# A change to a kernel

A Trainium2 kernel in raw Bass. Each change is traced through the code before it is run; then its result is given, and at the end why.

## The inputs

From the reference program:

~~~python
D_MODEL = 1024
BATCH = 1
SEQ = 256
DEPTH = 1
DEC_BATCH = 1
DEC_SEQ = 512
PAST_LEN = 128
POOL_WINDOWS = (2, 4, 8, 16)
N_POOL_GROUPS = 4
POOL_GROUP_DIM = D_MODEL // 8
POOL_DIM = N_POOL_GROUPS * POOL_GROUP_DIM
N_ATT_HEADS = 8
ATT_HEAD_DIM = D_MODEL // (2 * N_ATT_HEADS)
ATT_V_DIM = 2 * ATT_HEAD_DIM
ATT_DIM = N_ATT_HEADS * ATT_V_DIM
QKV_DIM = 3 * ATT_DIM
IN_DIM = POOL_DIM + QKV_DIM
ROPE_THETA = 10000.0
Q_BLOCK = 128
N_BRANCHES = 2
PEER_HEADS = 8
PEER_KEYS = 128
PEER_EXPERTS = PEER_KEYS * PEER_KEYS
PEER_TOPK = 16
PEER_KEY_DIM = 128
PEER_HALF = PEER_KEY_DIM // 2
TOKEN_CHUNK = 128
NORM_EPS = 1e-6
kernel_name = "hybrid_pool_diffattn_peer_encoder"
_drawn_inputs = setup_inputs
def setup_inputs(seed: int = 0) -> dict:
    key = jax.random.key(seed)
    ks = jax.random.split(key, 32)
    f32 = jnp.float32
    nrm = lambda k, shape, s: jax.random.normal(k, shape, dtype=f32) * s
    L, D = DEPTH, D_MODEL
    return {
        "x_prompt": nrm(ks[0], (BATCH, SEQ, D), 1.0),
        "x_sample": nrm(ks[1], (DEC_BATCH, DEC_SEQ, D), 1.0),
        "c_prompt": nrm(ks[2], (BATCH, D), 1.0),
        "c_sample": nrm(ks[3], (DEC_BATCH, D), 1.0),
        "w_ada": nrm(ks[4], (L, D, 6 * D), D ** -0.5),
        "b_ada": nrm(ks[5], (L, 6 * D), 0.02),
        "g_norm1": 1.0 + nrm(ks[6], (L, D), 0.02),
        "w_in": nrm(ks[7], (L, D, IN_DIM), D ** -0.5),
        "pool_w": nrm(ks[8], (L, N_POOL_GROUPS, POOL_GROUP_DIM, POOL_GROUP_DIM), POOL_GROUP_DIM ** -0.5),
        "pool_scale": 1.0 + nrm(ks[9], (L, POOL_DIM), 0.1),
        "w_pool_out": nrm(ks[10], (L, POOL_DIM, D), POOL_DIM ** -0.5),
        "lam_q1": nrm(ks[11], (L, ATT_HEAD_DIM), 0.1),
        "lam_k1": nrm(ks[12], (L, ATT_HEAD_DIM), 0.1),
        "lam_q2": nrm(ks[13], (L, ATT_HEAD_DIM), 0.1),
        "lam_k2": nrm(ks[14], (L, ATT_HEAD_DIM), 0.1),
        "g_sub": 1.0 + nrm(ks[15], (L, ATT_V_DIM), 0.02),
        "w_att_out": nrm(ks[16], (L, ATT_DIM, D), ATT_DIM ** -0.5),
        "w_gate": nrm(ks[17], (L, D, N_BRANCHES * D), D ** -0.5),
        "b_gate": nrm(ks[18], (L, N_BRANCHES * D), 0.02),
        "w_out": nrm(ks[19], (L, D, D), D ** -0.5),
        "g_norm2": 1.0 + nrm(ks[20], (L, D), 0.02),
        "w_peer_q": nrm(ks[21], (L, D, PEER_HEADS * PEER_KEY_DIM), D ** -0.5),
        "peer_keys": nrm(ks[22], (L, PEER_HEADS, 2, PEER_KEYS, PEER_HALF), PEER_HALF ** -0.5),
        "peer_u": nrm(ks[23], (L, PEER_EXPERTS, D), D ** -0.5),
        "peer_v": nrm(ks[24], (L, PEER_EXPERTS, D), PEER_HEADS ** -0.5),
        "g_final": 1.0 + nrm(ks[25], (D,), 0.02),
    }
def setup_inputs(seed=0):
    import zlib
    import numpy as np
    out = dict(_drawn_inputs(seed))
    spreads = {}
    factors = {'g_norm1': 3.728,
     'lam_k1': 3.525,
     'lam_q2': 3.7,
     'lam_k2': 4.762,
     'g_sub': 15.879,
     'b_gate': 7.79,
     'g_norm2': 9.541,
     'g_final': 7.405}
    for name, (base, spread) in spreads.items():
        noise = np.random.default_rng([zlib.crc32(name.encode()), seed]).standard_normal(out[name].shape)
        drawn = base * np.exp(spread * noise) if base else spread * noise
        out[name] = __import__('jax').numpy.asarray(drawn.astype(out[name].dtype))
    for name, factor in factors.items():
        out[name] = (out[name] * factor).astype(out[name].dtype)
    return out
~~~

## The kernel

This version passes the check below. Parts that the changes do not touch are left out, as marked.

~~~python
from contextlib import ExitStack
import numpy as np
import concourse.bass as bass
from concourse import mybir
F32 = mybir.dt.float32
F32R = mybir.dt.float32r
U32 = mybir.dt.uint32
ALU = mybir.AluOpType
ACT = mybir.ActivationFunctionType
AX = mybir.AxisListType
P = 128
D = 1024
KC = D // P
HEADS = 8
HALF = 64
TOPK = 16
SEQS = (256, 512)
# ... lines 18 to 27 left out
SEARCH_BODIES = 5
CROWDED = 29
# ... lines 30 to 46 left out
C_ID, C_ONE, C_ROT, C_IOTA, C_EDGE, C_N = 0, 128, 256, 384, 512, 512 + 4 * 16
V_G1, V_G2, V_BADA, V_BGATE, V_PSC, V_GSUB, V_LAM, V_N = 0, 8, 16, 64, 80, 84, 85, 85 + 4 * 64
def after(eng, sem, n):
    if isinstance(n, int) and n <= 0:
        return
    eng.wait_ge(sem, n)
def build(nc, consts, params, rope, keys, pool_w, g_final, x_t, weights, c_rows, table, rows_in, outs):
    with ExitStack() as ctx:
        def sb(name, shape, dt=F32):
            return ctx.enter_context(nc.sbuf_tensor(name, shape, dt))
        def sem(name):
            return ctx.enter_context(nc.semaphore(name))
# ... lines 59 to 61 left out
        x1_dram = scratch("x1_scratch", blocks, P, D)
        xg_dram = scratch("xg_scratch", 2, P, D)
        score_dram = scratch("score_scratch", blocks * HEADS, P, 2 * P)
        gt2_dram = scratch("gt2_scratch", 2, P, D)
        gate_dram = scratch("gate_scratch", QUARTERS, P, P, STAGE)
        act_dram = scratch("act_scratch", P, P, SEQS[1])
        cst = sb("cst", [P, C_N])
        ident, ones, rot = cst[:, C_ID:C_ID + P], cst[:, C_ONE:C_ONE + P], cst[:, C_ROT:C_ROT + P]
        iota = cst[:, C_IOTA:C_IOTA + P]
        edge = cst[:, C_EDGE:C_EDGE + 64].rearrange("p (g n) -> p g n", g=4)
        mod = sb("mod", [P, 48, 2])
        scl = sb("scl", [P, 2, 2, KC])
        modsum = sb("modsum", [P, 2, 2])
        small = sb("small", [P, 16])
        gsub = sb("gsub", [P, 1])
        nlam = sb("nlam", [P, 1])
        score_in = sb("score_in", [P, 2, 2, P])
        best, besti, bestf = sb("best", [P, 2, TOPK]), sb("besti", [P, 2, TOPK], U32), sb("bestf", [P, 2, TOPK])
        cand = sb("cand", [P, 2, TOPK, TOPK])
        pair = sb("pair", [P, TOPK])
        jbest, jhalf, jf = sb("jbest", [P, TOPK], U32), sb("jhalf", [P, 2, TOPK], U32), sb("jf", [P, 2, TOPK])
        sel = sb("sel", [P, 3, 2 * P])
        gsum = sb("gsum", [P, 16])
        pick_e, pick_g = sb("pick_e", [P, SLOTS], U32), sb("pick_g", [P, SLOTS])
        fin = sb("fin", [P, 16])
# ... lines 87 to 89 left out
        f_x1b, f_yb = sb("f_x1b", [P, 4, D]), sb("f_yb", [P, 4, D])
        trunk_memory = ExitStack()
        def trunk_sb(name, shape, dt=F32):
            return trunk_memory.enter_context(nc.sbuf_tensor(name, shape, dt))
# ... lines 94 to 138 left out
        qh = lay(2, SMAX)
        place[0] = base_topk + KC * SMAX
        sc = lay(2, 4 * 2 * P)
        x1tok = lay(2, D)
        gt2row = lay(D)
# ... lines 144 to 155 stand in the diff
        hot1, hot2, hot2g = (hot_memory.enter_context(nc.sbuf_tensor(n, [P, 2, 4, P], F32))
                             for n in ("hot1", "hot2", "hot2g"))
        hot_memory.close()
        c_hi, c_lo = sb("c_hi", [P, 2, SMAX], F32R), sb("c_lo", [P, 2, SMAX], F32R)
        def whole(t):
            names = "abcd"[:len(t.shape) - 1]
            return t.rearrange("p %s -> p (%s)" % (" ".join(names), " ".join(names)))
        late = whole(staged[:])[:, 0:5 * D].rearrange("p (x n) -> p x n", x=5)
        f_gf, f_gt2, f_x1a = late[:, 0, :], (late[:, 1, :], late[:, 2, :]), late[:, 3:5, :]
        dot, cf = small[:, 8:12], small[:, 12:16]
        sums, var = fin[:, 0:6], fin[:, 8:14]
        ps = ctx.enter_context(nc.psum_tensor("ps", [P, 8, 512], F32))
# ... lines 168 to 176 left out
        scaled, n_rounded, n_split = sem("scaled"), sem("n_rounded"), sem("n_split")
# ... lines 178 to 193 left out
        x1_turned, x1_copied, x1_stored = sem("x1_turned"), sem("x1_copied"), [sem("x1_stored0"), sem("x1_stored1")]
# ... lines 195 to 202 left out
        shifted, exped, sel_ready, sel_turned, sel_copied, expert_ready = (
            sem("shifted"), sem("exped"), sem("sel_ready"), sem("sel_turned"), sem("sel_copied"), sem("expert_ready"))
        hot1_ready, hot2_ready, hot2g_ready = sem("hot1_ready"), sem("hot2_ready"), sem("hot2g_ready")
        g_done, g_copied = sem("g_done"), sem("g_copied")
        picked = sem("picked")
        gates_stored = [sem("gates_stored0"), sem("gates_stored1")]
        raw_in = [sem("raw_in%d" % i) for i in range(4)]
        hi_ready, lo_ready, tile_done = sem("hi_ready"), sem("lo_ready"), sem("tile_done")
# ... lines 211 to 218 left out
        fin_in, x1b_in, y_ready, y_squared, y_var, y_rstd, y_final, y_stored = (
            sem("fin_in"), sem("x1b_in"), sem("y_ready"), sem("y_squared"), sem("y_var"),
# ... lines 221 to 223 left out
        def all_done(eng):
            n = phases[id(eng)] = phases.get(id(eng), 0) + 1
            eng.drain()
            eng.sem_inc(phase, 1)
# ... lines 228 to 233 left out
        def load_scores(eng, early, s):
            after(eng, score_free, s if early else s + 15)
            u, slot = (s, 0) if early else (s + 16, s % 2)
            eng.dma_start(score_in[:, slot].rearrange("p a n -> p (a n)"),
# ... lines 238 to 249 stand in the diff
            if k < 4 * CROWDED:
                return (k - 4 * SEARCH_BODIES,)
            return tuple(range(96 + 4 * (k - 4 * CROWDED), 100 + 4 * (k - 4 * CROWDED)))
        def search_of(k):
            if k < 4 * SEARCH_BODIES - 2:
                return k // 2, (0, 1) if k % 2 == 0 else (2, 3)
            if k < 4 * SEARCH_BODIES or k // 4 + 4 > 31:
# ... lines 257 to 262 left out
        qbase = [0, HEADS * SEQS[0] // P]
        tbase = [0, SEQS[0] // P]
        @block.sync
        def _(sp):
# ... lines 267 to 272 stand in the diff
                return weights[bass.ds(u, 1)].rearrange("a p n -> (a p) n")
            for u in range(ADA_RING):
                load_unit(weights[u], u)
            for g, S in enumerate(SEQS):
# ... lines 277 to 312 left out
                for tb in range(S // P):
                    sp.wait_ge(x1_copied, tbase[g] + tb + 1)
                    sp.dma_start(x1_dram[tbase[g] + tb], x1tok[:, tb % 2, :]).then_inc(x1_stored[tb % 2], 16)
                if g + 1 < len(SEQS):
                    sp.wait_ge(x1_copied, tbase[g] + S // P)
                    sp.wait_ge(scaled, 2 * KC)
# ... lines 319 to 321 left out
                sp.dma_start(gt2_dram[g], gt2row).then_inc(gt2_stored, 16)
                for h in range(HEADS):
                    sp.wait_ge(keyed_copied, 8 * g + h + 1)
                    dst = score_dram.rearrange("(t h) p n -> h p t n", h=HEADS)[h, :, tbase[g]:tbase[g] + S // P, :]
# ... lines 326 to 333 left out
                        sp.dma_start(xg_dram[x], xg_row[:, x, :]).then_inc(xg_stored, 16)
                for j in range(2):
                    sp.wait_ge(x1_stored[j], 16 * (tbase[g] + S // P) // 2)
                    sp.wait_ge(scores_stored[j], 64 * (g + 1))
# ... lines 338 to 348 stand in the diff
            def load_gates(i, half):
                after(sp, coef_ready, 4 * i - 4)
                src = gate_dram[:, :, bass.ds(4 * i, 4), :]
                sp.dma_start(gate_in[:, half].rearrange("p q j s -> p q (j s)"),
                             src.rearrange("q p j s -> p q (j s)")).then_inc(gate_loaded[half], 16)
            def load_act(i, t):
                after(sp, c_lo_ready, 4 * i + (t - 3))
# ... lines 356 to 363 stand in the diff
                sp.dma_start(x_tok[:, x, :], xg_dram[x]).then_inc(x_in, 16)
            for k in range(P):
                i, t = k // 4, k % 4
                load_tile(k + 4)
                if t == 0 and 0 < i < SEARCH_BODIES:
                    load_scores(sp, False, 2 * i + 1)
                if t == 2 and i < SEARCH_BODIES - 1:
                    load_scores(sp, False, 2 * i + 2)
                if t == 0 and SEARCH_BODIES <= i < 27:
                    load_scores(sp, False, i + 5)
                if k == P - 1:
# ... lines 375 to 391 stand in the diff
                    sp.wait_ge(lo_ready, K - 3)
                    sp.dma_start(raw[:, t, :], table[bass.ds(4 * i + (t + 4), 1), :, D:2 * D].rearrange("a p n -> (a p) n")
                                 ).then_inc(raw_in[t], 16)
                    load_act(i + 1, t)
# ... lines 396 to 406 stand in the diff
                for half in range(2):
                    i = 2 * ii + half
                    for t in range(4):
                        step(i, t, half)
# ... lines 411 to 416 stand in the diff
                sp.wait_ge(y_final, 3 + j)
                sp.dma_start(outs[1][0, j * P:(j + 1) * P, :], f_yb[:, j, :]).then_inc(y_stored, 16)
            sp.wait_ge(y_stored, 96)
        @block.tensor
        def _(pe):
            mm = nc.tensor.matmul
            pe.wait_ge(consts_in, 32)
            for g, S in enumerate(SEQS):
# ... lines 425 to 463 left out
                after(pe, keyed_copied, 8 * g)
# ... lines 465 to 490 left out
                def sum_head(m):
                    pe.wait_ge(o_squared, m + 1)
                    after(pe, o_var, m)
                    mm(ps[:, 6, 0:S], ones, sq[:, 0, 0:S], start=True, stop=True).then_inc(o_summed, 1)
                def head(h, par_, do_proj, do_att):
# ... lines 496 to 500 left out
                    def scores(j):
                        if j == 0:
                            for x in "qk":
                                after(pe, roped[x], hg)
                        after(pe, expd_ready, q0 + j - two)
# ... lines 506 to 513 left out
                    def turn(j):
# ... lines 515 to 517 left out
                        after(pe, turned_copied, q0 + j)
# ... lines 519 to 522 left out
                    def project(x, i, bank, free_sem=None, free_n=0, part=(0, 1)):
                        after(pe, free_sem, free_n)
# ... lines 525 to 676 left out
                pe.wait_ge(x1_copied, tbase[g] + B)
# ... lines 678 to 719 left out
            def score(k, t):
                pe.wait_ge(lo_ready, k + 1)
# ... lines 722 to 727 left out
            def combine(k, t, start=False, stop=False):
                pe.wait_ge(lo_ready, k + (P + 1))
# ... lines 730 to 743 left out
            def gate_step(s, parity, taken):
                pe.wait_ge(sel_copied, taken)
                pe.wait_ge(hot1_ready, s + 1)
                pe.wait_ge(hot2g_ready, s + 1)
# ... lines 748 to 751 left out
                last.then_inc(g_done, 1)
# ... lines 753 to 792 left out
        def _(act):
            A = nc.scalar.activation
            act.wait_ge(consts_in, 32)
            act.wait_ge(c_in, 16)
            for x in range(2):
                A(sigm[:, 4 * x:4 * x + 4], c_row[:, 4 * x:4 * x + 4], ACT.Sigmoid).then_inc(c_sigmoid, 1)
            act.wait_ge(lam_dot, 1)
            A(small[:, 2:4], small[:, 0:2], ACT.Exp).then_inc(lam_exp, 1)
            for g, S in enumerate(SEQS):
                B = S // P
                nsq = 2 * KC * g
                def squares(n0):
                    for c in range(KC):
                        if c >= 2:
                            act.wait_ge(sq_summed, n0 + c - 1)
                        A(sq[:, c % 2, 0:S], hbuf[:, c, 0:S], ACT.Square).then_inc(sq_ready, 1)
# ... lines 809 to 811 left out
                if g == 0:
                    act.wait_ge(var_ready, 1)
                    A(rstd[:, 0:S], rstd[:, 0:S], ACT.Sqrt).then_inc(rstd_ready, 1)
# ... lines 815 to 818 left out
                if g:
                    act.wait_ge(var_ready, 2 * g + 1)
                    A(rstd[:, 0:S], rstd[:, 0:S], ACT.Sqrt).then_inc(rstd_ready, 1)
                def shift(n, dst, c):
                    act.wait_ge(scaled, KC * (2 * g + n) + c + 1)
# ... lines 824 to 826 left out
                def split_weights(j, u, i, later=0):
                    act.wait_ge(unit_in[u % 2], 16 * later + 16 * (u // 2 + 1))
                    o = (u % 2) * UNIT + i * TILE
                    nc.scalar.copy(w_hi[:, j, :], ring[:, o:o + TILE]).then_inc(w_hi_ready, 1)
                if g == 0:
                    for c in range(KC):
                        act.wait_ge(scaled, c + 1)
                        A(n_plain[c], hbuf[:, c, 0:S], ACT.Identity, bias=mod[:, c, 0:1]).then_inc(n_shifted, 1)
# ... lines 835 to 838 left out
                for c in range(4):
                    act.wait_ge(p_done, 4 * g + c + 1)
                    nc.scalar.copy(pbuf[:, c, PAD:PAD + S], ps[:, c % 2, 0:S]).then_inc(p_copied, 1)
# ... lines 842 to 845 left out
                def root_variance(x):
                    half = ovar[:, x * HEADS // 2:(x + 1) * HEADS // 2, 0:S]
                    act.wait_ge(o_var, 8 * g + (x + 1) * HEADS // 2)
                    A(half, half, ACT.Sqrt).then_inc(o_rstd, 1)
# ... lines 850 to 856 left out
                def head(h, par_, do_proj, do_att):
# ... lines 858 to 862 left out
                    def expo(j):
# ... lines 864 to 866 left out
                        for m in range(2):
                            last = A(expd[:, pe_, m, 0:S], score_bank(j, m), ACT.Exp,
                                     bias=small[:, 4 + 2 * pe_ + m:5 + 2 * pe_ + m], scale=HALF ** -0.5,
# ... lines 870 to 877 left out
                    def raw_out(x, i, bank):
                        act.wait_ge(proj[x], hg + 1)
                        if x == "v":
                            after(act, v_turned, hg)
                            nc.scalar.copy(vh[:, 0, 0:S], ps[:, bank, 0:S]).then_inc(vt_copied, 1)
                        else:
                            after(act, roped[x], hg)
                            nc.scalar.copy(qkraw[:, i, 0:S], ps[:, bank, 0:S]).then_inc(copied[x], 1)
                    def mix_out(c):
                        act.wait_ge(mix_done, 4 * g + c + 1)
                        A(pdif[:, c, 0:S], ps[:, 7, 0:S], ACT.Copy,
                          scale=par[:, V_PSC + c:V_PSC + c + 1]).then_inc(mix_copied, 1)
# ... lines 890 to 902 left out
                    if do_att:
# ... lines 904 to 910 left out
                        nc.scalar.copy(vh[:, 1, 0:S], ps[:, 7 - 2 * two, 0:S]).then_inc(copied["v"], 1)
# ... lines 912 to 950 left out
                    if do_att:
                        act.wait_ge(pv_done, hg)
                        after(act, o_summed, hg - 1)
                        A(sq[:, 0, 0:S], ps[:, 1, 0:S], ACT.Square).then_inc(o_squared, 1)
# ... lines 955 to 957 left out
                        nc.scalar.copy(dst, ps[:, 1, 0:S]).then_inc(o_copied, 1)
# ... lines 959 to 975 left out
                def round_z(c):
                    act.wait_ge(z_ready, 8 * g + c + 1)
                    nc.scalar.copy(n_hi[:, c, 0:S], zbuf[:, c, 0:S]).then_inc(z_rounded, 1)
                for c in range(KC):
# ... lines 980 to 988 left out
                    for m in range(2):
                        last = A(expd[:, c % 2, m, 0:S], ps[:, zbanks[c % 2][m], 0:S], ACT.Sigmoid,
                                 bias=par[:, V_BGATE + 8 * m + c:V_BGATE + 8 * m + c + 1])
# ... lines 992 to 1005 left out
                def x1_out(t):
                    act.wait_ge(x1_turned, tbase[g] + t + 1)
                    if t >= 2:
                        act.wait_ge(x1_stored[t % 2], 16 * ((tbase[g] + t) // 2))
                    nc.scalar.copy(x1tok[:, t % 2, :].rearrange("p (a n) -> p a n", a=2),
                                   ps[:, 6:8, :]).then_inc(x1_copied, 1)
                act.wait_ge(var_ready, 2 * g + 2)
                A(rstd[:, 0:S], rstd[:, 0:S], ACT.Sqrt).then_inc(rstd_ready, 1)
                for c in range(KC + g):
# ... lines 1015 to 1018 left out
                    if g and c:
                        act.wait_ge(norm_done, KC * g + c)
                        nc.scalar.copy(n_hi[:, c - 1, 0:S], obuf[:, c - 1, 0:S]).then_inc(h2_rounded, 1)
                act.wait_ge(gt2_done, g + 1)
                nc.scalar.copy(gt2row.rearrange("p (a n) -> p a n", a=2), ps[:, 6:8, :]).then_inc(gt2_copied, 1)
                for h in range(HEADS + 1):
                    if h < HEADS:
# ... lines 1026 to 1028 left out
                        nc.scalar.copy(qh[:, h % 2, 0:S], ps[:, h % 2, 0:S]).then_inc(pq_copied, 1)
                        if g and h < HEADS - 3:
                            late_weights(KC + 3 + h)
                    if g == 0 and h in (4, 6):
                        x = h // 2 - 2
                        act.wait_ge(xg_turned, x + 1)
                        nc.scalar.copy(xg_row[:, x, :].rearrange("p (a n) -> p a n", a=2), ps[:, 6:8, :]
                                       ).then_inc(xg_copied, 1)
                    if h:
# ... lines 1038 to 1042 left out
                        nc.scalar.copy(sc[:, m % 2, 0:2 * S].rearrange("p (a n) -> p a n", n=512),
                                       ps[:, bank:bank + S // 256, :]).then_inc(keyed_copied, 1)
            copy = nc.scalar.copy
            def split_tile(i, t):
                after(act, raw_in[t % 4], 16 * i + 16 * (t // 4 + 1))
                after(act, tile_done, 4 * i + (t - 1))
                copy(t_hi[:, t % 2, :], raw[:, t % 4, :]).then_inc(hi_ready, 1)
            def gelu(k):
                act.wait_ge(tile_done, k + 1)
                after(act, act_stored[k % 4], 16 * (k // 4))
                A(act_out[:, k % 4, :], ps[:, k % 2, :], ACT.Gelu).then_inc(gelu_done, 1)
            def split_coef(k, t):
                act.wait_ge(coef_ready, k + 1)
# ... lines 1056 to 1066 stand in the diff
                if s % 8 == 0 and Q >= 2:
                    act.wait_ge(gates_stored[Q % 2], 16 * (Q // 2))
                act.wait_ge(g_done, s + 1)
                copy(staged[:, Q % 2, :, col:col + 4],
                     ps[:, 2 + s % 2, :].rearrange("p (t k) -> p k t", t=4)).then_inc(g_copied, 1)
                if s % 8 == 7:
                    act.wait_ge(g_copied, s + 1)
                    act.dma_start(gate_dram[Q], staged[:, Q % 2]).then_inc(gates_stored[Q % 2], 16)
            def exp_block(b0, nb, n):
                act.wait_ge(shifted, n)
                v = sel[:, 2, b0 * P:(b0 + nb) * P]
                A(v, v, ACT.Exp).then_inc(exped, 1)
# ... lines 1079 to 1086 stand in the diff
                A(dot[:, t:t + 1], dot[:, t:t + 1], ACT.Gelu)
                act.drain()
                A(cf[:, t:t + 1], dot[:, t:t + 1], ACT.Copy, scale=pick_g[:, bass.ds(j, 1)]).then_inc(cf_ready, 1)
            exp_block(0, 2, 1)
            all_done(act)
            split_tile(0, 0)
            for k in range(P):
                stage, t = (k // 4 - SEARCH_BODIES) // 8 + 1, k % 4
# ... lines 1095 to 1100 stand in the diff
                    scale_hot(s)
                    if s:
# ... lines 1103 to 1111 stand in the diff
            gelu(P - 1)
            split_coef(0, 0)
            def square(x, src):
                act.wait_ge(y_ready, x + 1)
                A(f_x1a[:, x, :] if x < 2 else f_x1b[:, x - 2, :], src, ACT.Square, accum_out=sums[:, x:x + 1]).then_inc(y_squared, 1)
            def root(x):
                act.wait_ge(y_var, x + 1)
                A(var[:, x:x + 1], var[:, x:x + 1], ACT.Sqrt).then_inc(y_rstd, 1)
            def turn(i, t, static=None, last=False):
                if not (last and t == 3):
                    split_tile(32 + i, t + 1)
                    split_coef(4 * i + (t + 1), t + 1)
                for j in (slots_of(static) if static is not None else (4 * i + (P + t),)):
                    gathered(j - 1, (j - 1) % 4 if static is not None else (t + 3) % 4)
# ... lines 1126 to 1134 stand in the diff
                    turn(i, t)
            for t in range(4):
                turn(31, t, last=True)
            gathered(SLOTS - 1, 3)
            square(1, g_acc[:, 1, :])
# ... lines 1140 to 1149 left out
        def _(dve):
            V = nc.vector
            tt, ts, stt = V.tensor_tensor, V.tensor_scalar, V.scalar_tensor_tensor
            iota16 = iota[:, 0:TOPK]
# ... lines 1154 to 1166 left out
            def search(early, s, col, part):
# ... lines 1168 to 1178 left out
                elif part == 2:
                    tt(cand[:, 0], best[:, 0, :].unsqueeze(2).broadcast_to(square),
                       best[:, 1, :].unsqueeze(1).broadcast_to(square), ALU.add)
# ... lines 1182 to 1189 left out
                else:
                    V.tensor_copy(sel[:, 2, bass.ds(col, TOPK)], pair[:])
                    tt(cand[:].rearrange("p x a b -> p (x a) b"),
                       jf[:].rearrange("p x a -> p (x a)").unsqueeze(2).broadcast_to((P, 2 * TOPK, TOPK)),
                       iota16.unsqueeze(1).broadcast_to((P, 2 * TOPK, TOPK)), ALU.is_equal)
                    dve.drain()
                    tt(cand[:], cand[:], bestf[:].unsqueeze(2).broadcast_to((P, 2, TOPK, TOPK)), ALU.mult)
                    dve.drain()
                    V.tensor_reduce(sel[:, 0:2, bass.ds(col, TOPK)], cand[:], AX.X, ALU.add)
# ... lines 1199 to 1201 left out
            tt(rtmp[:, 0:128].rearrange("p (m n) -> p m n", m=2), lamv[:, :, 0, :], lamv[:, :, 1, :], ALU.mult)
# ... lines 1203 to 1209 left out
            def row_sum(out, tile, g, dump):
                V.tensor_tensor_reduce(out=dump, in0=tile, in1=c_row[:, 4 * g:4 * g + 4, :], scale=1.0, scalar=0.0,
# ... lines 1212 to 1215 left out
            def add_bias(c0, c1, g):
                tt(mod[:, c0:c1, g], mod[:, c0:c1, g], par[:, V_BADA + c0:V_BADA + c1], ALU.add)
# ... lines 1218 to 1221 left out
            def both_groups(c, x, home, landed, i):
# ... lines 1223 to 1228 left out
                if i == 1:
                    dve.drain()
                    tt(mod[:, bass.ds(c, 2), :], modsum[:], par[:, bass.ds(V_BADA + c, 2)].unsqueeze(2).broadcast_to((P, 2, 2)),
                       ALU.add).then_inc(ada_done, 1)
            def second_group(c, x, landed):
# ... lines 1234 to 1238 left out
                tt(mod[:, bass.ds(c, 2), 1:2], modsum[:, :, 1:2], par[:, bass.ds(V_BADA + c, 2)].unsqueeze(2),
# ... lines 1240 to 1250 left out
            for u in range(ADA_RING):
# ... lines 1252 to 1254 left out
                dve.sem_inc(ada_done, 1)
            for x, home in enumerate((ovar, obuf)):
# ... lines 1257 to 1264 left out
                dve.sem_inc(ada_done, 1)
# ... lines 1266 to 1268 left out
            for g, S in enumerate(SEQS):
# ... lines 1270 to 1275 left out
                def norm(n, dst):
                    if g or n:
                        dve.wait_ge(sq_summed, nsq + KC * (n + 1))
                        inverse(rstd[:, 0:S], ps[:, 2, 0:S], D).then_inc(var_ready, 1)
                    dve.wait_ge(rstd_ready, 2 * g + n + 1)
                    for d in range(KC + 2 * max(1 - n, g)):
                        if d < KC:
                            stt(out=dst[:, d, 0:S], in0=hbuf[:, d, 0:S], scalar=scl[:, g, n, d:d + 1],
                                in1=rstd[:, 0:S], op0=ALU.mult, op1=ALU.mult).then_inc(scaled, 1)
# ... lines 1285 to 1308 left out
                def head(h, par_, do_proj, do_att):
# ... lines 1310 to 1332 left out
                    def rope_(x, i):
# ... lines 1334 to 1336 left out
                        tt(dst, qkraw[:, i, 0:S], cossin[:, 0, 0:S], ALU.mult)
                        dve.wait_ge(rotated[x], hg + 1)
                        tt(rtmp[:, 0:S], ps[:, 2, 0:S], cossin[:, 1, 0:S], ALU.mult)
                        dve.drain()
                        tt(dst, dst, rtmp[:, 0:S], ALU.add).then_inc(roped[x], 1)
# ... lines 1342 to 1383 left out
                def branches(c, j):
# ... lines 1385 to 1387 left out
                    tt(z, ps[:, zbanks[j][3], 0:S], expd[:, j, 0, 0:S], ALU.mult)
                    tt(att, ps[:, zbanks[j][2], 0:S], att, ALU.mult)
                    dve.drain()
                    tt(z, z, att, ALU.add).then_inc(z_ready, 1)
# ... lines 1392 to 1408 left out
                def split_z(c):
                    dve.wait_ge(z_rounded, c + 1)
                    tt(n_lo[:, c, 0:S], zbuf[:, c, 0:S], n_hi[:, c, 0:S].bitcast(F32), ALU.subtract
# ... lines 1412 to 1444 left out
                            search(True, i, 16 * i, part)
            four = (P, 4, P)
            def hot_keys(s):
                j = s % 2
# ... lines 1449 to 1457 stand in the diff
            def coefficient(i, t, half):
                dve.wait_ge(act_loaded[t % 4], 16 * i + 16)
                dve.wait_ge(gate_loaded[half], 16 * (i // 2) + 16)
                c = act_in[:, t % 4, :].rearrange("p (q s) -> p q s", q=QUARTERS)
                tt(c, c, gate_in[:, half, :, t % 4, :], ALU.mult).then_inc(coef_ready, 1)
            def split_coef(k, t):
                dve.wait_ge(c_hi_ready, k + 1)
                tt(c_lo[:, t % 2, :], act_in[:, t % 4, :], c_hi[:, t % 2, :].bitcast(F32),
                   ALU.subtract).then_inc(c_lo_ready, 1)
            def shift_block(b0, nb):
# ... lines 1468 to 1471 left out
                tt(v, v, gsum[:, 0:h].unsqueeze(2).broadcast_to((P, h, TOPK)), ALU.subtract).then_inc(shifted, 1)
            def norm_block(b0, nb, n, out, done):
# ... lines 1474 to 1480 left out
                tt(out.rearrange("p (h k) -> p h k", k=TOPK), v, gsum[:, 0:h].unsqueeze(2).broadcast_to((P, h, TOPK)),
                   ALU.mult).then_inc(done, 1)
            def row_dot(j, t, x):
                dve.wait_ge(row_in[t], 16 * (j // 4) + 16 if isinstance(j, int) else j)
                V.tensor_tensor_reduce(out=rows[:, t, 0:D], in0=rows[:, t, 0:D], in1=x_tok[:, x, :], scale=1.0, scalar=0.0,
                                       op0=ALU.mult, op1=ALU.add, accum_out=dot[:, t:t + 1]).then_inc(dotted, 1)
            def row_add(j, t, x, opens=False):
                dve.wait_ge(cf_ready, j + 1)
                if opens:
                    ts(g_acc[:, x, :], rows[:, t, D:2 * D], cf[:, t:t + 1], None, ALU.mult).then_inc(row_used, 1)
                else:
                    stt(out=g_acc[:, x, :], in0=rows[:, t, D:2 * D], scalar=cf[:, t:t + 1], in1=g_acc[:, x, :],
# ... lines 1493 to 1503 left out
            for k in range(P):
                i, t = k // 4, k % 4
                block = (i + 1 - SEARCH_BODIES) // 8 + 2 if (i + 1 - SEARCH_BODIES) % 8 == 0 else None
# ... lines 1507 to 1510 left out
                for j in slots_of(k):
# ... lines 1512 to 1517 left out
                if block is not None and t == 2:
                    half = block % 2
                    norm_block(half, 1, block, sel[:, 2, half * P:(half + 1) * P], sel_ready)
            coefficient(0, 0, 0)
            coefficient(0, 1, 0)
            dve.wait_ge(g_done, STEPS)
            split_coef(0, 0)
            dve.wait_ge(lo_ready, P + 1)
            def invert(x):
                dve.wait_ge(y_squared, x + 1)
                inverse(var[:, x:x + 1], sums[:, x:x + 1], D).then_inc(y_var, 1)
            def scale(x, y):
                dve.wait_ge(y_rstd, x + 1)
                stt(out=y, in0=y, scalar=var[:, x:x + 1], in1=f_gf, op0=ALU.mult, op1=ALU.mult).then_inc(y_final, 1)
            def finish_gathered(x):
                y = g_acc[:, x, :]
                dve.wait_ge(fin_in, 80)
                dve.drain()
                tt(y, y, f_gt2[0], ALU.mult)
                dve.drain()
                tt(y, y, f_x1a[:, x, :], ALU.add).then_inc(y_ready, 1)
            def turn(i, t, half, static=None, last=False):
                if static is not None:
                    slots = slots_of(static)
                    use_slot(slots[0])
                else:
                    dve.wait_ge(row_in[t], 16 * i + 16 * (P // 4 + 1))
                    V.tensor_tensor_reduce(out=rows[:, t, 0:D], in0=rows[:, t, 0:D], in1=x_tok[:, 1, :], scale=1.0,
                                           scalar=0.0, op0=ALU.mult, op1=ALU.add, accum_out=dot[:, t:t + 1]
                                           ).then_inc(dotted, 1)
                if not (last and t == 3):
                    split_coef(4 * i + (t + 1), t + 1)
                    dve.wait_ge(hi_ready, 4 * i + (P + t + 2))
                    tt(t_lo[:, (t + 1) % 2, :], raw[:, (t + 1) % 4, :], t_hi[:, (t + 1) % 2, :].bitcast(F32),
                       ALU.subtract).then_inc(lo_ready, 1)
# ... lines 1553 to 1555 left out
                if not (last and t >= 2):
                    over = t >= 2
                    if over:
                        dve.wait_ge(act_loaded[t - 2], 16 * i + 32)
                        dve.wait_ge(gate_loaded[1 - half], (8 * (i - half) + 16) if half == 0 else 8 * (i - 1) + 32)
                    else:
                        dve.wait_ge(act_loaded[t + 2], 16 * i + 16)
                        dve.wait_ge(gate_loaded[half], 8 * (i - half) + 16)
                    c = act_in[:, (t + 2) % 4, :].rearrange("p (q s) -> p q s", q=QUARTERS)
                    tt(c, c, gate_in[:, 1 - half if over else half, :, (t + 2) % 4, :], ALU.mult).then_inc(coef_ready, 1)
                if static is None:
                    dve.drain()
                    row_add(4 * i + (P + t - 1), (t + 3) % 4, 1)
# ... lines 1569 to 1579 stand in the diff
                    for t in range(4):
                        turn(2 * ii + half, t, half)
            for i in (30, 31):
                for t in range(4):
                    turn(i, t, i % 2, last=i == 31)
# ... lines 1585 to 1587 left out
            dve.wait_ge(x1b_in, 64)
            def merge(j):
                dve.wait_ge(last_done, j + 1)
                y = f_yb[:, j, :]
                tt(y.rearrange("p (a n) -> p a n", a=2), ps[:, bank_of(j):bank_of(j) + 2, :],
                   f_gt2[1].rearrange("p (a n) -> p a n", a=2), ALU.mult)
                dve.drain()
                tt(y, y, f_x1b[:, j, :], ALU.add).then_inc(y_ready, 1)
            invert(1)
            scale(1, g_acc[:, 1, :])
# ... lines 1598 to 1601 left out
            scale(2, f_yb[:, 0, :])
            invert(3)
            merge(3)
            scale(3, f_yb[:, 1, :])
            invert(4)
            scale(4, f_yb[:, 2, :])
            invert(5)
            scale(5, f_yb[:, 3, :])
        @block.gpsimd
        def _(pool):
# ... lines 1612 to 1671 left out
            def lower_tile(K, t):
                pool.wait_ge(hi_ready, K + 1)
                G.tensor_tensor(t_lo[:, t % 2, :], raw[:, t % 4, :], t_hi[:, t % 2, :].bitcast(F32), ALU.subtract
                                ).then_inc(lo_ready, 1)
            def gather(j):
                after(pool, row_used, j - 3)
# ... lines 1678 to 1684 left out
            for k in range(2 * P):
                if k < P:
                    lower_tile(k + 1, k + 1)
                for j in slots_of(k):
# ... lines 1689 to 1709 left out
def kernel(**inputs):
# ... lines 1711 to 1733 left out
    def cols(v):
# ... lines 1735 to 1765 left out
~~~

## The check

Each version is built for the chip and then run in the instruction-level simulator with its race detector on. The run must end, and the outputs must be finite and agree with the reference within bounds. A version can fail by a data race, a semaphore race, a deadlock, NaN or inf, wrong values, a read of memory that it has not written, or a refusal by the build. The simulator fills memory that was never written with NaN and refuses most reads of bytes that still belong to an earlier tile. The race detector takes semaphore waits and drains, with what follows from them, as order. Queue order serves between TensorE's matmuls and transposes, except in the row-tile case below; on another engine it does not order a compute instruction's write after an earlier compute instruction's read, whatever the distance. It also counts as data races, when nothing orders them, two engines on one PSUM bank and 32-partition quadrant, reads included; two matmuls from different row tiles of one tiling mode into one bank and quadrant; and two Pool instructions in which different Q7 cores both read or both write the same 16 partitions, the cores being counted from each operand's start partition. A wait on an engine's compute instruction covers its earlier compute instructions. Most reads of SBUF or PSUM bytes last written under another tensor's name are refused, padding included.

## Change 1, to the kernel above

~~~diff
--- before.py
+++ after.py
@@ -144,12 +144,12 @@
         diag = lay(KC, P)
         xg_row = lay(2, D)
         trunk_memory.close()
-        raw = sb("raw", [P, 4, D])
         t_hi, t_lo = sb("t_hi", [P, 2, D], F32R), sb("t_lo", [P, 2, D], F32R)
         act_out, act_in = sb("act_out", [P, 4, SMAX]), sb("act_in", [P, 4, SMAX])
+        raw = sb("raw", [P, 4, D])
         gate_in = sb("gate_in", [P, 2, QUARTERS, 4, STAGE])
         staged = sb("staged", [P, 2, P, STAGE])
-        sel_t = sb("sel_t", [P, 3, 2 * P])
+        sel_t, sel_n = sb("sel_t", [P, 3, 2 * P]), sb("sel_n", [P, 2, 2 * P])
         rows = sb("rows", [P, 4, 2 * D])
         x_tok, g_acc = sb("x_tok", [P, 2, D]), sb("g_acc", [P, 2, D])
         hot_memory = ExitStack()
@@ -238,12 +238,17 @@
                           score_dram[bass.ds(u, 1)].rearrange("a p n -> (a p) n")
                           ).then_inc(score_loaded[0 if early else 1 + slot], 16)
         def slots_of(k):
-            if k < 4 * SEARCH_BODIES:
+            if k < 16 or P - 4 <= k < P:
                 return ()
             if k < 4 * CROWDED:
-                return (k - 4 * SEARCH_BODIES,)
-            j = 96 + 2 * (k - 4 * CROWDED)
-            return (j, j + 1) if k < P + 8 else (k,)
+                return (k - 16,)
+            if k < P - 4:
+                j = 100 + 2 * (k - 4 * CROWDED)
+                return (j, j + 1)
+            if k < P + 4:
+                return (k - 12,)
+            j = 120 + 2 * (k - P - 4)
+            return (j, j + 1) if k < P + 16 else (k,)
         def steps_of(k):
             if k < 4 * SEARCH_BODIES or k >= P - 4:
                 return ()
@@ -267,6 +272,10 @@
             sp.dma_start(par[:], params).then_inc(consts_in, 16)
             sp.dma_start(cst[:], consts).then_inc(consts_in, 16)
             sp.dma_start(c_row, c_rows).then_inc(c_in, 16)
+            def load_tile(K):
+                after(sp, lo_ready, K - 3)
+                n = K // P
+                sp.dma_start(raw[:, K % 4, :], table[K % P, :, n * D:(n + 1) * D]).then_inc(raw_in[K % 4], 16)
             def load_unit(u, half):
                 sp.dma_start(ring[:, half * UNIT:(half + 1) * UNIT], u).then_inc(unit_in[half], 16)
             def weight_unit(u):
@@ -338,11 +347,12 @@
                 sp.wait_ge(gt2_stored, 16 * (g + 1))
                 if g == 0:
                     sp.wait_ge(xg_stored, 32)
+                else:
+                    sp.wait_ge(scaled, 4 * KC)
+                    sp.wait_ge(x1_copied, tbase[g] + S // P)
+                    for k in range(4):
+                        load_tile(k)
             all_done(sp)
-            def load_tile(K):
-                after(sp, lo_ready, K - 3)
-                n = K // P
-                sp.dma_start(raw[:, K % 4, :], table[K % P, :, n * D:(n + 1) * D]).then_inc(raw_in[K % 4], 16)
             def store_act(k):
                 sp.wait_ge(gelu_done, k + 1)
                 sp.dma_start(act_dram[k], act_out[:, k % 4, :]).then_inc(act_stored[k % 4], 16)
@@ -356,8 +366,6 @@
                 after(sp, act_stored[t], 16 * i + 16)
                 sp.dma_start(act_in[:, t, :], act_dram[bass.ds(4 * i + t, 1)].rearrange("a p n -> (a p) n")
                              ).then_inc(act_loaded[t], 16)
-            for k in range(4):
-                load_tile(k)
             for x in range(2):
                 load_scores(sp, False, x)
             for x in range(2):
@@ -375,17 +383,12 @@
                     for half in range(2):
                         sp.wait_ge(gates_stored[half], 16 * QUARTERS // 2)
                     load_gates(0, 0)
-                    load_act(0, 0)
+                if k == P // 2:
+                    for t in range(4):
+                        load_act(0, t)
                 if k:
                     store_act(k - 1)
             store_act(P - 1)
-            load_gates(1, 1)
-            for t in range(1, 4):
-                load_act(0, t)
-            sp.dma_start(f_gf, g_final).then_inc(fin_in, 16)
-            for x in range(2):
-                sp.dma_start(f_gt2[x], gt2_dram[x]).then_inc(fin_in, 16)
-                sp.dma_start(f_x1a[:, x, :], x1_dram[x]).then_inc(fin_in, 16)
             def step(i, t, half, last=False):
                 if not last:
                     K = 4 * i + (P + 4 + t)
@@ -396,11 +399,15 @@
             for i in range(4):
                 for t in range(4):
                     step(i, t, i % 2)
+                    if i == 0 and t == 0:
+                        load_gates(1, 1)
                 load_gates(i + 2, i % 2)
                 if i == 0:
-                    for j in range(4):
-                        sp.dma_start(f_x1b[:, j, :], x1_dram[2 + j]).then_inc(x1b_in, 16)
-                if i == 2:
+                    sp.dma_start(f_gf, g_final).then_inc(fin_in, 16)
+                    for x in range(2):
+                        sp.dma_start(f_gt2[x], gt2_dram[x]).then_inc(fin_in, 16)
+                        sp.dma_start(f_x1a[:, x, :], x1_dram[x]).then_inc(fin_in, 16)
+                if i == 3:
                     sp.wait_ge(y_final, 1)
                     sp.dma_start(outs[0][0, 0:P, :], g_acc[:, 0, :]).then_inc(y_stored, 16)
             with sp.Fori(2, 15) as ii:
@@ -411,6 +418,8 @@
                     load_gates(i + 2, half)
             for t in range(4):
                 step(30, t, 0)
+            for j in range(4):
+                sp.dma_start(f_x1b[:, j, :], x1_dram[2 + j]).then_inc(x1b_in, 16)
             sp.wait_ge(y_final, 2)
             sp.dma_start(outs[0][0, P:2 * P, :], g_acc[:, 1, :]).then_inc(y_stored, 16)
             for j in range(4):
@@ -1056,11 +1065,22 @@
                 act.wait_ge(tile_done, k + (P - 1))
                 copy(c_hi[:, t % 2, :], act_in[:, t % 4, :]).then_inc(c_hi_ready, 1)
             def scale_hot(s):
-                act.wait_ge(hot2_ready, s + 1)
+                col = P * ((s // 32) % 2) + 4 * (s % 32)
+                if s >= 96:
+                    act.wait_ge(hot2_ready, s - 95)
+                    act.wait_ge(g_done, s - 1)
+                    for x in range(4):
+                        last = A(hot2g[:, s % 2, x, :], hot2[:, s % 2, x, :], ACT.Copy,
+                                 scale=sel_t[:, 2, col + x:col + x + 1])
+                    last.then_inc(hot2g_ready, 1)
+                    return
+                for x in range(4):
+                    A(hot2[:, s % 2, x, :], iota, ACT.Abs, bias=sel_n[:, 0, col + x:col + x + 1])
+                act.drain()
                 after(act, g_done, s - 1)
-                col = P * ((s // 32) % 2) + 4 * (s % 32)
                 for x in range(4):
-                    last = A(hot2g[:, s % 2, x, :], hot2[:, s % 2, x, :], ACT.Copy, scale=sel_t[:, 2, col + x:col + x + 1])
+                    last = A(hot2g[:, s % 2, x, :], hot2[:, s % 2, x, :], ACT.Relu,
+                             bias=sel_t[:, 2, col + x:col + x + 1], scale=sel_n[:, 1, col + x:col + x + 1])
                 last.then_inc(hot2g_ready, 1)
             def copy_gates(s):
                 Q, col = s // 8, 4 * (s % 8)
@@ -1079,8 +1099,11 @@
             def take_block(stage):
                 act.wait_ge(sel_turned, stage)
                 half = (stage + 1) % 2
-                copy(sel_t[:, :, half * P:(half + 1) * P], ps[:, 2, 0:3 * P].rearrange("p (x n) -> p x n", x=3)
-                     ).then_inc(sel_copied, 1)
+                copy(sel_t[:, :, half * P:(half + 1) * P], ps[:, 2, 0:3 * P].rearrange("p (x n) -> p x n", x=3))
+                A(sel_n[:, :, half * P:(half + 1) * P], ps[:, 2, P:3 * P].rearrange("p (x n) -> p x n", x=2), ACT.Copy,
+                  scale=-1.0)
+                act.drain()
+                act.sem_inc(sel_copied, 1)
             def gathered(j, t):
                 act.wait_ge(dotted, j + 1)
                 after(act, row_used, j - 3)
@@ -1095,6 +1118,9 @@
                 if t == 0 and (k // 4 - SEARCH_BODIES) % 8 == 0 and stage:
                     take_block(stage)
                 split_tile(k // 4, t + 1)
+                for j in slots_of(k):
+                    if j:
+                        gathered(j - 1, (j - 1) % 4)
                 if k:
                     gelu(k - 1)
                 for s in steps_of(k):
@@ -1103,9 +1129,6 @@
                         copy_gates(s - 1)
                 if k == P - 4:
                     copy_gates(STEPS - 1)
-                for j in slots_of(k):
-                    if j:
-                        gathered(j - 1, (j - 1) % 4)
                 if t == 1 and (k // 4 + 1 - SEARCH_BODIES) % 8 == 0:
                     b = (k // 4 + 1 - SEARCH_BODIES) // 8 + 2
                     exp_block(b % 2, 1, b)
@@ -1126,9 +1149,9 @@
             for i in range(4):
                 for t in range(4):
                     turn(i, t, static=P + 4 * i + t)
-                    if (i, t) == (1, 2):
+                    if (i, t) == (2, 2):
                         square(0, g_acc[:, 0, :])
-                    if (i, t) == (2, 0):
+                    if (i, t) == (3, 0):
                         root(0)
             with act.Fori(4, 31) as i:
                 for t in range(4):
@@ -1449,9 +1472,10 @@
                 half = (s // 32) % 2
                 cols = slice(P * half + 4 * (s % 32), P * half + 4 * (s % 32) + 4)
                 dve.wait_ge(sel_copied, s // 32 + 1)
-                after(dve, hot2g_ready, s - 1)
-                tt(hot2[:, j], sel_t[:, 1, cols].unsqueeze(2).broadcast_to(four), iota.unsqueeze(1).broadcast_to(four),
-                   ALU.is_equal).then_inc(hot2_ready, 1)
+                if s >= 96:
+                    dve.wait_ge(hot2g_ready, s - 1)
+                    tt(hot2[:, j], sel_t[:, 1, cols].unsqueeze(2).broadcast_to(four),
+                       iota.unsqueeze(1).broadcast_to(four), ALU.is_equal).then_inc(hot2_ready, 1)
                 after(dve, g_done, s - 1)
                 tt(hot1[:, j], sel_t[:, 0, cols].unsqueeze(2).broadcast_to(four), iota.unsqueeze(1).broadcast_to(four),
                    ALU.is_equal).then_inc(hot1_ready, 1)
@@ -1569,11 +1593,11 @@
             for i in range(4):
                 for t in range(4):
                     turn(i, t, i % 2, static=P + 4 * i + t)
-                    if (i, t) == (1, 1):
+                    if (i, t) == (2, 1):
                         finish_gathered(0)
-                    if (i, t) == (1, 3):
+                    if (i, t) == (2, 3):
                         invert(0)
-                    if (i, t) == (2, 1):
+                    if (i, t) == (3, 1):
                         scale(0, g_acc[:, 0, :])
             with dve.Fori(2, 15) as ii:
                 for half in range(2):
~~~

### Trace

1. The hunks in order:
   - Layout: `raw` moves behind `act_in`; `sel_n` `[P, 2, 256]` is added.
   - `slots_of`: a new k-to-slot map.
   - SP: `load_tile` is defined earlier; four tile loads move before `all_done(sp)`; `load_act(0, t)` moves to k=64; `load_gates(1, 1)`, the `fin_in` loads, the `x1b_in` loads and the first output store move later.
   - ACT: `scale_hot` computes the one-hot by Abs and Relu for s<96; `take_block` also writes `sel_n`; `gathered` moves ahead of `gelu` and `scale_hot` in the k loop; `square(0)` and `root(0)` move.
   - DVE: `hot_keys` writes `hot2` only for s>=96; `finish_gathered`, `invert` and `scale` move.

2. Space. Per partition the late tensors are raw 16, t_hi/t_lo 16, act 16, gate_in 16, staged 32, sel_t+sel_n 5, rows 32, x_tok+g_acc 16 and hot 12 KiB, taking STAGE 32 and QUARTERS 16 from `4 * (s % 8)` and the 512 columns. That is 161 KiB = 164864 bytes. `f_x1b` and `f_yb` add 32768. The printed small tensors (cst 2304, sel 3072, score_in 2048, cand 2048, picks 2048, the rest about 1500) add about 13000. The sum is about 210650 against about 212800 (about 208 KiB). It fits with about 2150 to spare; lines 87 to 89 are left out, so this stays a small open risk.

3. Early loads of `raw`. Do they overwrite live trunk bytes? For g=1 SP has first waited for `scores_stored[j]` 128, which follows all 16 `keyed_copied`, then `gt2_stored`, `scaled` 32 and `x1_copied` 6. Stored scores follow the last projection, so the trunk's readers in PE, ACT and DVE are behind those waits as far as printed. `raw_in` counts do not change, and `split_tile(0, 0)` still comes after `all_done(act)`.

4. The slot map. k=16..115 gives 0..99; 116..123 gives 100..115 in pairs; 124..127 gives none; 128..131 gives 116..119; 132..143 gives 120..143 in pairs; 144 gives 144. No slot is missed or doubled. Slot 128 falls at k=136, (i,t)=(2,0), where row 127 is added, so `finish_gathered(0)` at (2,1) is late enough. `square(0)` at (2,2), `invert` at (2,3), `root` at (3,0), `scale` at (3,1) and the store after i=3 follow in order.

5. The Abs/Relu one-hot. `sel_n[:, 0]` = -key2 and `sel_n[:, 1]` = -gate. Abs gives |iota-key|; Relu gives gate - gate*|iota-key|, which is the gate at the match and 0 elsewhere for a positive softmax gate. Is `hot2` overwritten while read? Abs(s) follows Relu(s-2), but the `act.drain()` inside `scale_hot(s-1)` stands between them. DVE's first write at s=96 waits for `hot2g_ready` 95, covering the read at s=94. The count `hot2_ready, s - 95` is 1 at s=96. Values and order close.

6. `take_block`. Two reads of bank 2, then `act.drain()` and `act.sem_inc(sel_copied, 1)`; PE's `gate_step` waits for `sel_copied` before reusing the bank. `sel_n` is written before its first read, and a drain separates them. Closed.

7. SP moves. `load_act(0, t)` at k=64 waits for `act_stored[t]` 16, already issued by `store_act(0..3)`. `load_gates(1, 1)` follows step (0,0); its first use is DVE turn (0,2), and step (0,0) needs `lo_ready` 129, which DVE waits for before the turns. `x1b_in` is needed only by `merge`. The late loads into `staged` come after `gates_stored`. Closed.

8. The move of `gathered` in ACT. At k=116 `steps_of` gives s=96..99 and `slots_of` gives (100, 101). ACT now runs `gathered(99)` and `gathered(100)` before `scale_hot(96)`. `gathered(100)` does `act.wait_ge(dotted, j + 1)`, that is 101, which is DVE's `row_dot(100)`. For single slots, k=20..115, the call is `gathered(j - 1)`, whose dot belongs to the previous k, so no trouble arises there.

9. Where does DVE do `row_dot(100)` relative to `hot_keys(96..99)`? The lines around `for j in slots_of(k):` are left out, so the order must come from what the passing version needs. `use_slot(j)` must include `row_add(j-1)`: after the last static turn (slot 143) the loop's first trip does the dot of 144 and `row_add` of 143, and static turns have no other printed add. `row_add(j-1)` waits for `cf_ready` j, from `gathered(j - 1)`.
   In the passing version ACT at k=116 runs `scale_hot(96..99)` before `gathered(95)`, and each `scale_hot(s)` waits for `hot2_ready` s+1. Had DVE put `use_slot(96)` before any of `hot_keys(96..99)`, ACT would wait for `hot_keys` and DVE for `cf_ready`. So DVE issues all four `hot_keys` before that k's slots, unless the hidden loop splits a slot's dot from its add.

10. Following that order in the new version at k=116:
   - DVE `hot_keys(96)` waits for `hot2g_ready` 95 and `hot_keys(97)` for 96; both are met by steps up to 95.
   - DVE `hot_keys(98)` does `dve.wait_ge(hot2g_ready, s - 1)`, value 97. Only `scale_hot(96)` raises the count from 96 to 97.
   - ACT's `scale_hot(96)` stands behind `gathered(100)`, which waits for `dotted` 101.
   - `row_dot(100)` stands on DVE behind `hot_keys(98)`.

   ACT waits for DVE and DVE for ACT. Each queue runs strictly in order (the Trainium skill's PSUM page calls the ScalarE and VectorE queues strict FIFO), so neither gets past. The `g_done` 97 wait in `hot_keys(98)` has the same dependence through PE's `hot2g_ready` wait.

11. Would something else release it? Dots up to 99 are done at k=115, giving `dotted` 100, one short. Pool only gathers rows and posts no `dotted`. The old order had no such cycle because all four scalings preceded `gathered`. The pair at k=116 is where the move first bites.

12. Weighing: layout, values, counts and the early loads close on the printed lines, with a small doubt about space. The fault met first would be the ACT/DVE cycle at k=116, certain on every schedule if the slot helper does its dot and its add together after the hot keys, as step 9 infers. The hidden lines of the DVE loop are the remaining doubt. The forecast is a deadlock.

Verdict before the run: it deadlocks (chance of passing: 24 in 100).

### Result

The version deadlocked.

~~~text
DeadlockException: Deadlock detected!
simulate(): machine quiescent with 7 timeline(s) still parked — deadlock:
  Core 0: DVE waits for ACT, ACT waits for DVE.
  The program has branches, so an instruction said to be still to come may never run.
  Core 0: DVE is stuck at I-13743 (TensorTensor, kernel.py:1477): hot2g_ready (Sem194) is 96 and must be >= 97. ACT I-9058 (Activation, kernel.py:1073) would add 1, but comes 10 instructions after I-9046, where ACT is stuck; 31 more instructions would add to it.
  Core 0: ACT is stuck at I-9046 (EventSemaphore, just before kernel.py:1110): dotted (Sem227) is 100 and must be >= 101. DVE I-16472 (ISA, kernel.py:1509) would add 1, but comes 6 instructions after I-13743, where DVE is stuck; 59 more instructions would add to it.
  Core 0: PL is stuck at I-15519 (RegisterMove, just before kernel.py:1702): row_used (Sem229) is 99 and must be >= 100. DVE I-13755 (TensorScalarPtr, kernel.py:1516) would add 1, but comes 8 instructions after I-13743, where DVE is stuck; 60 more instructions would add to it.
  Core 0: PE is stuck at I-4939 (RegisterAlu, just before kernel.py:759): hot2g_ready (Sem194) is 96 and must be >= 97. ACT I-9058 (Activation, kernel.py:1073) would add 1, but comes 10 instructions after I-9046, where ACT is stuck; 31 more instructions would add to it.
  Core 0: SP is stuck at I-835 (DMACopy, kernel.py:358): gelu_done (Sem207) is 115 and must be >= 116. ACT I-9052 (Activation, kernel.py:1062) would add 1, but comes 5 instructions after I-9046, where ACT is stuck; 12 more instructions would add to it.
~~~

## Trying a fix

Step 10 found it: at k=116 ACT, holding `dotted` 100, waits for 101 in `gathered(100)`, while DVE's `hot_keys(98)` holds `hot2g_ready` 96 and needs 97 from `scale_hot(96)`. A repair must put only a pair's second `gathered` behind the scalings; its first keeps its new place.

~~~diff
--- before.py
+++ after.py
@@ -1119,5 +1119,5 @@
                     take_block(stage)
                 split_tile(k // 4, t + 1)
-                for j in slots_of(k):
+                for j in slots_of(k)[:1]:
                     if j:
                         gathered(j - 1, (j - 1) % 4)
@@ -1130,4 +1130,6 @@
                 if k == P - 4:
                     copy_gates(STEPS - 1)
+                for j in slots_of(k)[1:]:
+                    gathered(j - 1, (j - 1) % 4)
                 if t == 1 and (k // 4 + 1 - SEARCH_BODIES) % 8 == 0:
                     b = (k // 4 + 1 - SEARCH_BODIES) // 8 + 2
~~~

The early call at k=117 needs `dotted` 102, which DVE posts in its k=116 pass using only ACT work up to `gathered(100)`; later pairs repeat this. Slot order and semaphore counts stay. The open risks lie past the stop: the paired static turns, the moved finish of group 0, and a race over DVE's `hot2` writes from `hot_keys(98)` on. On the printed lines these close, so a pass is likelier than not. Chance of passing: 72 in 100.

The patched version passed the check.

The run ends with no race and with values in bounds, so the forecast's open risks did not show; the patched version was not run on a chip. The patch cures the fault, giving up the earlier place of the second `gathered` at k=116 to 123 only. The forecast's account of DVE's passes leans on the left-out lines of its loop. The static turns hold no scalings, so their paired calls need no such mend. The try says that a repair must move only a pair's second `gathered`; moving both calls of a pair back behind the scalings would break the cycle as well, but would undo the move for the pairs.

## Why change 1 failed

The rule comes from the code and the message: on an in-order queue a wait must not stand ahead of an instruction that the wait's own producer needs. Before the change, `scale_hot` stood ahead of every `gathered` of the same k, which protected these lines. The Trainium skill's PSUM page calls the ScalarE and VectorE queues strict FIFO, so a chip would hang too (not run).

The trace in hindsight. Steps 8 to 10 decided it. Step 8 starts the single slots at k=20, where the new map starts them at k=16; this changes nothing in the verdict. Step 9 inferred DVE's order, hot keys before the slot's dot and add, for left-out lines from what the passing version needs; the message confirms it, with the dot 6 and the `row_used` add 8 instructions behind the stuck one. Step 11 says that Pool only gathers rows, but Pool's printed loop also runs `lower_tile`; that posts `lo_ready` and not `dotted`, so the verdict stands. The space doubt of step 2 is settled, since this version was built and simulated. The other closings, steps 3 to 7, agree with the pass of the patched version, whose repair leaves those lines alone.

To carry over. When waits are moved ahead of other work on one engine, check for each of them whether its producer needs work that now stands behind the wait. A trip that handles two items is a good place to look first, since the second item's producer may run in the same trip.
